# A change to a kernel

A Trainium2 kernel in raw Bass. Each change is traced through the code before it is run; then its result is given, and at the end why.

## The inputs

From the reference program:

~~~python
D_MODEL = 1024
BATCH = 1
SEQ = 512
DEPTH = 1
CTX_LEN = 256
GRID_W = 64
D_MIX = D_MODEL
POOL_WIDTH = D_MIX // 4
POOL_WINDOWS = (2, 4, 8, 16)
POOL_GROUP = POOL_WIDTH // len(POOL_WINDOWS)
ATTN_WIDTH = D_MIX - POOL_WIDTH
HEAD_DIM = 64
N_HEADS = ATTN_WIDTH // HEAD_DIM
N_KV_HEADS = 4
GQA_GROUP = N_HEADS // N_KV_HEADS
KV_WIDTH = N_KV_HEADS * HEAD_DIM
PROJ_WIDTH = POOL_WIDTH + ATTN_WIDTH + 2 * KV_WIDTH
Q_BLOCK = 128
ROPE_THETA = 10000.0
AXIS_DIM = HEAD_DIM // 2
N_EXPERTS = 64
TOP_K = 8
N_GROUPS = 8
TOPK_GROUPS = 4
EXPERT_FF = 256
SHARED_FF = 256
ROUTED_SCALE = 2.5
EXPERT_BLOCK = 256
ALPHA = (2.0 * DEPTH) ** 0.25
BETA = (8.0 * DEPTH) ** -0.25
LN_EPS = 1e-5
RMS_EPS = 1e-6
kernel_name = 'hybrid_pool_gqa_moe_dit_layer'
_drawn_inputs = setup_inputs
def setup_inputs(seed: int = 0) -> dict:
    key = jax.random.key(seed)
    ks = jax.random.split(key, 26)
    def nrm(k, shape, scale):
        return scale * jax.random.normal(k, shape, jnp.float32)
    Dm = D_MODEL
    return {
        'x': nrm(ks[0], (BATCH, SEQ, Dm), 1.0),
        'c': nrm(ks[1], (BATCH, Dm), 1.0),
        'ctx': nrm(ks[2], (BATCH, CTX_LEN, Dm), 1.0),
        'c_ctx': nrm(ks[3], (Dm,), 1.0),
        'w_mod': nrm(ks[4], (DEPTH, Dm, 6 * Dm), 0.5 * Dm ** -0.5),
        'b_mod': nrm(ks[5], (DEPTH, 6 * Dm), 0.02),
        'w_in': nrm(ks[6], (DEPTH, Dm, PROJ_WIDTH), Dm ** -0.5),
        'q_norm': 1.0 + nrm(ks[7], (DEPTH, HEAD_DIM), 0.05),
        'k_norm': 1.0 + nrm(ks[8], (DEPTH, HEAD_DIM), 0.05),
        'pool_w': nrm(ks[9], (DEPTH, len(POOL_WINDOWS), POOL_GROUP, POOL_GROUP), POOL_GROUP ** -0.5),
        'pool_scale': 1.0 + nrm(ks[10], (DEPTH, POOL_WIDTH), 0.05),
        'w_out': nrm(ks[11], (DEPTH, D_MIX, Dm), BETA * D_MIX ** -0.5),
        'ln1_g': 1.0 + nrm(ks[12], (DEPTH, Dm), 0.05),
        'ln1_b': nrm(ks[13], (DEPTH, Dm), 0.02),
        'w_router': nrm(ks[14], (DEPTH, Dm, N_EXPERTS), Dm ** -0.5),
        'router_bias': nrm(ks[15], (DEPTH, N_EXPERTS), 0.01),
        'w_gate': nrm(ks[16], (DEPTH, N_EXPERTS, Dm, EXPERT_FF), Dm ** -0.5),
        'w_up': nrm(ks[17], (DEPTH, N_EXPERTS, Dm, EXPERT_FF), Dm ** -0.5),
        'w_down': nrm(ks[18], (DEPTH, N_EXPERTS, EXPERT_FF, Dm), BETA * EXPERT_FF ** -0.5),
        'ws_gate': nrm(ks[19], (DEPTH, Dm, SHARED_FF), Dm ** -0.5),
        'ws_up': nrm(ks[20], (DEPTH, Dm, SHARED_FF), Dm ** -0.5),
        'ws_down': nrm(ks[21], (DEPTH, SHARED_FF, Dm), BETA * SHARED_FF ** -0.5),
        'ln2_g': 1.0 + nrm(ks[22], (DEPTH, Dm), 0.05),
        'ln2_b': nrm(ks[23], (DEPTH, Dm), 0.02),
    }
def setup_inputs(seed=0):
    import zlib
    import numpy as np
    out = dict(_drawn_inputs(seed))
    spreads = {}
    factors = {'ctx': 5.687,
     'c_ctx': 3.032,
     'q_norm': 8.0,
     'k_norm': 8.0,
     'pool_scale': 7.515,
     'ln2_b': 2.913}
    for name, (base, spread) in spreads.items():
        noise = np.random.default_rng([zlib.crc32(name.encode()), seed]).standard_normal(out[name].shape)
        drawn = base * np.exp(spread * noise) if base else spread * noise
        out[name] = __import__('jax').numpy.asarray(drawn.astype(out[name].dtype))
    for name, factor in factors.items():
        out[name] = (out[name] * factor).astype(out[name].dtype)
    return out
~~~

## The kernel

This version passes the check below. Parts that the changes do not touch are left out, as marked.

~~~python
from contextlib import ExitStack
import numpy as np
import concourse.bass as bass
from concourse import mybir
F32 = mybir.dt.float32
U32 = mybir.dt.uint32
I32 = mybir.dt.int32
ALU = mybir.AluOpType
ACT = mybir.ActivationFunctionType
AX = mybir.AxisListType.X
P = 128
D = 1024
SEQ = 512
CTX = 256
NT = SEQ // P
NC = CTX // P
# ... lines 17 to 19 left out
HD = 64
NH = 12
NKV = 4
GQ = NH // NKV
QW = NH * HD
KW = NKV * HD
PROJ = POOLW + QW + 2 * KW
KEYS = CTX + SEQ
KT = KEYS // P
# ... lines 29 to 47 left out
C_ID, C_IOTA, C_UT, C_IDM, C_SLOT = 0, 128, 640, 768, 772
# ... lines 49 to 51 left out
def constants():
# ... lines 53 to 59 left out
    ax = HD // 2
# ... lines 61 to 65 left out
    sin = np.repeat(np.sin(ang), 2, axis=-1)
    sin[:, 0::2] *= -1
    t[:, T_COS:T_COS + NT * HD] = cos.reshape(NT, P, HD).transpose(1, 0, 2).reshape(P, -1)
    t[:, T_SIN:T_SIN + NT * HD] = sin.reshape(NT, P, HD).transpose(1, 0, 2).reshape(P, -1)
    for g, w in enumerate(WINDOWS):
# ... lines 71 to 76 stand in the diff
    ctx = ExitStack()
    with ctx:
        def sb(name, cols, dt=F32):
            return ctx.enter_context(nc.sbuf_tensor(name, [P, cols], dt))
        def sem(name):
            return ctx.enter_context(nc.semaphore(name))
# ... lines 83 to 85 left out
        cm = sb("cm", 2048)
# ... lines 87 to 91 left out
        att = sb("att", 4608)
# ... lines 93 to 96 left out
        gains = sb("gains", 2 * HD)
# ... lines 98 to 104 left out
        negmax = sb("negmax", 2)
        rowsum = sb("rowsum", 2)
        recips = sb("recips", 2)
# ... lines 108 to 117 left out
        ident = con[:, C_ID:C_ID + P]
# ... lines 119 to 129 left out
        mixA = xm[:, 1024:4096].rearrange("p (c t) -> p c t", c=6)
# ... lines 131 to 134 left out
        cmT = cm[:, :].rearrange("p (c t) -> p c t", c=DC)
        hperm = cm[:, 0:1024]
        r_sc = cm[:, 1024:1280]
        r_sel = cm[:, 1280:1536]
        r_mask = cm[:, 1536:1792]
        posm = cm[:, 1792:2048]
        mrow = kq[0:2, 0:2048]
        brow_a = kq[0:1, 2048:4096]
        kT = kq[:, 0:3072].rearrange("p (h k) -> p h k", h=NKV)
        qT = kq[:, 3072:6144].rearrange("p (h t) -> p h t", h=6)
# ... lines 145 to 148 left out
        vall = vr[:, :].rearrange("p (k d) -> p k d", k=KT)
# ... lines 150 to 153 left out
        sg_t = pmix[:, 256:512]
        xT = [lnr[:, 0:1024], lnr[:, 1024:2048]]
        crow = att[:, 0:2048].rearrange("p (t d) -> p t d", t=NC)
        pU = att[:, 0:2 * UP].rearrange("p (c t) -> p c t", c=2)
        pS2 = att[:, 2 * UP:4 * UP].rearrange("p (c t) -> p c t", c=2)
# ... lines 159 to 165 stand in the diff
        ws_gu_flat = att[:, 0:4096]
        ws_gu = ws_gu_flat.rearrange("p (u c f) -> p u c f", u=2, c=DC)
        wrt_flat = tabs[:, 0:512]
        wrt = wrt_flat.rearrange("p (c e) -> p c e", c=DC)
        info = tabs[:, 512:1024].rearrange("p (t n) -> p t n", t=NT)
# ... lines 171 to 174 left out
        psum = ctx.enter_context(nc.psum_tensor("psum", [P, 8 * 512], F32))
        PS = [psum[:, 512 * b:512 * b + 512] for b in range(8)]
        PS3 = psum[:, :].rearrange("p (b n) -> p b n", b=8)
        ld_const, ld_temp, ld_c, ld_x, ld_ctx, ld_brow = (sem(n) for n in (
            "ld_const", "ld_temp", "ld_c", "ld_x", "ld_ctx", "ld_brow"))
        ld_wa = [sem(f"ld_wa{i}") for i in range(4)]
        ld_wb = [sem(f"ld_wb{i}") for i in range(2)]
        ld_wkv, ld_wqu, ld_small, ld_wout, ld_x2, ld_ln1, ld_ws, ld_ln2, ld_wr = (sem(n) for n in (
            "ld_wkv", "ld_wqu", "ld_small", "ld_wout", "ld_x2", "ld_ln1", "ld_ws", "ld_ln2", "ld_wr"))
        var_in, root_out = sem("var_in"), sem("root_out")
        ld_gu = [sem(f"ld_gu{i}") for i in range(4)]
        ld_dn = [sem(f"ld_dn{i}") for i in range(2)]
        ones_set, pw_zero = sem("ones_set"), sem("pw_zero")
        c_sigmoid, c_silu = sem("c_sigmoid"), sem("c_silu")
        moda_mm, moda_row, moda_tr, moda_col = sem("moda_mm"), sem("moda_row"), sem("moda_tr"), sem("moda_col")
        xtr, xtr_out = sem("xtr"), sem("xtr_out")
        xmod = sem("xmod")
        scaled, gemv, modb_mm, modb_out = sem("scaled"), sem("gemv"), sem("modb_mm"), sem("modb_out")
        tab_done = sem("tab_done")
        kv_mm, kv_sq, kv_v, kv_row, kv_tr, kv_tr_out, kv_free = (sem(n) for n in (
# ... lines 195 to 202 stand in the diff
            "sc_done", "masked", "pos_mm", "posm_done", "cnt_mm", "ov_col", "ov_tr", "ov_done"))
        sh_gu, sh_sig, sh_h, sh_tr, sh_hT, sh_dn, sh_ya, sh_yb, sh_pad = (sem(n) for n in (
            "sh_gu", "sh_sig", "sh_h", "sh_tr", "sh_hT", "sh_dn", "sh_ya", "sh_yb", "sh_pad"))
        sh_st = [sem("sh_st0"), sem("sh_st1")]
        sel_done, info_mm, idx_done, xg_zero, x_tr, xT_a, gu_mm, sig_done, h_done, h_tr, h_out, dn_mm, y_a, y_b = (
            sem(n) for n in ("sel_done", "info_mm", "idx_done", "xg_zero", "x_tr", "xT_a", "gu_mm",
                             "sig_done", "h_done", "h_tr", "h_out", "dn_mm", "y_a", "y_b"))
        gathered = [sem("gathered0"), sem("gathered1")]
        scattered = sem("scattered")
        ov_w, ov_sel, ov_info, ov_idx, ov_gat, ov_xtr, ov_xT, ov_gu, ov_sig, ov_h, ov_htr, ov_hT, ov_dn, ov_y, ov_scat = (
            sem("ov_" + n) for n in ("w", "sel", "info", "idx", "gat", "xtr", "xT", "gu", "sig", "h", "htr",
                                     "hT", "dn", "y", "scat"))
        ov_turn, row_moves = sem("ov_turn"), sem("row_moves")
        f_acc = [sem(f"f_acc{i}") for i in range(NT)]
        f_st, f_norm, f_out, f_stored = sem("f_st"), sem("f_norm"), sem("f_out"), sem("f_stored")
        dve_c, pool_c, hid_c, sid_c, ovd_c, att_c, f_in, f_mul, sc2_one = (sem(n) for n in (
# ... lines 219 to 235 left out
        def each_expert(eng, step):
            for e in range(4):
                step(e, e)
            with eng.Fori(0, ROUNDS) as i:
                for j in range(4):
                    step(i * 4 + (4 + j), j)
            for e in range(4 + 4 * ROUNDS, E):
# ... lines 243 to 248 stand in the diff
            sp.dma_start(cvec[:, 0:8], a["c"].rearrange("o (p k) -> p (o k)", k=DC)).then_inc(ld_c, 16)
            sp.dma_start(cvec[:, 8:16], a["c_ctx"].rearrange("(p k) -> p k", k=DC)).then_inc(ld_c, 16)
            sp.dma_start(wmod_a[0], wmod_v[:, 0, 0:2 * D]).then_inc(ld_wa[0], 16)
            sp.dma_start(xres[:, :].rearrange("p (t d) -> p t d", t=NT), x_v).then_inc(ld_x, 16)
            for k in range(1, 4):
# ... lines 254 to 257 left out
            sp.dma_start(gains[:, 0:HD], row_bcast("q_norm", 0, HD)).then_inc(ld_small, 16)
            sp.dma_start(gains[:, HD:2 * HD], row_bcast("k_norm", 0, HD)).then_inc(ld_small, 16)
# ... lines 260 to 263 left out
            for g in range(4):
                r, col = HD * (g % 2), P * (g // 2) + HD * (g % 2)
                sp.dma_start(pw[r:r + HD, col:col + HD], a["pool_w"][0, g]).then_inc(ld_small, 16)
# ... lines 267 to 282 left out
            sp.wait_ge(kv_mm, KT + NT)
# ... lines 284 to 286 left out
                sp.dma_start(gu_flat[s][:, 2048:4096], up_v[e]).then_inc(ld_gu[s], 16)
            sp.wait_ge(kv_tr, KT + NT)
            sp.dma_start(xrow, x_v).then_inc(ld_x2, 16)
            sp.dma_start(wrt_flat, wr_v).then_inc(ld_wr, 16)
# ... lines 291 to 298 stand in the diff
            sp.dma_start(ws_dn_flat, wsd_v).then_inc(ld_ws, 16)
            for t in range(NT):
                sp.wait_ge(hp_ready, t + 1)
                sp.dma_start(h_rows[P * t:P * t + P, :], hperm).then_inc(h_stored, 16)
# ... lines 303 to 316 left out
            def step(e, m):
                if not (is_int(e) and (e == 0 or e + 3 >= E)):
                    sp.wait_ge(gu_mm, e)
                    s = m % 4
                    sp.dma_start(gu_flat[s][:, 0:2048].rearrange("p (o n) -> p o n", o=1), gate_v[bass.ds(e + 3, 1)].rearrange("o p n -> p o n")).then_inc(ld_gu[s], 16)
                    sp.dma_start(gu_flat[s][:, 2048:4096].rearrange("p (o n) -> p o n", o=1), up_v[bass.ds(e + 3, 1)].rearrange("o p n -> p o n")).then_inc(ld_gu[s], 16)
                if not (is_int(e) and (e == 0 or e + 1 >= E)):
                    sp.wait_ge(dn_mm, e)
                    sp.dma_start(dn_flat[(m + 1) % 2].rearrange("p (o n) -> p o n", o=1), down_v[bass.ds(e + 1, 1)].rearrange("o p n -> p o n")).then_inc(ld_dn[(m + 1) % 2], 16)
            each_expert(sp, step)
# ... lines 327 to 329 left out
            with sp.Fori(0, MAXOVER) as j:
                with sp.If(j < n_over):
                    sp.wait_ge(ov_turn, j + 1)
                    ex = sp.value_load(ovcode[0:1, bass.ds(j, 1)], min_val=0, max_val=E - 1)
                    sp.dma_start(gu_flat[0][:, 0:2048].rearrange("p (o n) -> p o n", o=1), gate_v[bass.ds(ex, 1)].rearrange("o p n -> p o n")).then_inc(ov_w, 16)
                    sp.dma_start(gu_flat[0][:, 2048:4096].rearrange("p (o n) -> p o n", o=1), up_v[bass.ds(ex, 1)].rearrange("o p n -> p o n")).then_inc(ov_w, 16)
                    sp.dma_start(dn_flat[0].rearrange("p (o n) -> p o n", o=1), down_v[bass.ds(ex, 1)].rearrange("o p n -> p o n")).then_inc(ov_w, 16)
# ... lines 337 to 344 left out
        def _(pool):
# ... lines 346 to 369 left out
            inv = lnr[:, T_INV:T_INV + 2 * SEQ].rearrange("p (c t) -> p c t", c=2)
            lo = PAD
            pool.wait_ge(ld_temp, 16)
            for r, c, s in ((0, 0, pS2[:, 0]), (1, 0, pS4[:, 0]), (0, 1, pS8), (1, 1, pS16)):
# ... lines 374 to 379 stand in the diff
                if is_int(e) and e >= E:
                    return
                pool.wait_ge(idx_done, e + 1)
                if not (is_int(e) and e < 2):
                    pool.wait_ge(x_tr, e - 1)
                pool.sem_inc(row_moves, 1)
                nc.gpsimd.indirect_dma_start(out=xg[m % 2], out_offset=None, in_=h_rows,
                                             in_offset=bass.IndirectOffsetOnAxis(ap=gidx[:, m % 4:m % 4 + 1], axis=0),
                                             bounds_check=SEQ - 1, oob_is_err=False).then_inc(gathered[m % 2], 16)
            def scatter(e, m):
# ... lines 390 to 394 left out
                nc.gpsimd.indirect_dma_start(out=acc_rows,
                                             out_offset=bass.IndirectOffsetOnAxis(ap=sidx[:, m % 2:m % 2 + 1], axis=0),
# ... lines 397 to 402 left out
            def step(e, m):
                gather(e + 2, m + 2)
                if not (is_int(e) and e == 0):
                    scatter(e - 1, m - 1 + 4)
            each_expert(pool, step)
# ... lines 408 to 412 left out
            with pool.Fori(0, MAXOVER) as j:
                with pool.If(j < n_over):
                    pool.wait_ge(ov_idx, j + 1)
                    pool.sem_inc(row_moves, 1)
                    nc.gpsimd.indirect_dma_start(out=xg[0], out_offset=None, in_=h_rows,
                                                 in_offset=bass.IndirectOffsetOnAxis(ap=gidx[:, 0:1], axis=0),
# ... lines 419 to 421 left out
                    nc.gpsimd.indirect_dma_start(out=acc_rows,
                                                 out_offset=bass.IndirectOffsetOnAxis(ap=sidx[:, 0:1], axis=0),
# ... lines 424 to 428 left out
            for t in range(NT):
                pool.wait_ge(f_norm, t + 1)
                pool.wait_ge(ld_ln2, 32)
                nc.gpsimd.tensor_tensor(xm[:, D * t:D * t + D], xm[:, D * t:D * t + D], ln2[:, 0:D], ALU.mult).then_inc(f_mul, 1)
        @block.scalar
        def _(act):
            act.wait_ge(ld_c, 32)
            nc.scalar.activation(csig[:, :], cvec[:, :], ACT.Sigmoid).then_inc(c_sigmoid, 1)
            for g in range(12):
                act.wait_ge(xtr, g + 1)
                ps = PS[4 + g % 4]
                if g < 8:
                    nc.scalar.activation(xmT[:, g, :], ps[:, :], ACT.Copy).then_inc(xtr_out, 1)
                else:
                    nc.scalar.activation(cmT[:, 2 * (g - 8):2 * (g - 8) + 2, :], ps[:, :].rearrange("p (c t) -> p c t", c=2),
                                         ACT.Copy).then_inc(xtr_out, 1)
            def k_out(j):
                act.wait_ge(kv_tr, j + 1)
                nc.scalar.activation(kT[:, :, P * j:P * j + P], PS[4 + j % 2].rearrange("p (h k) -> p h k", h=NKV),
                                     ACT.Copy).then_inc(kv_tr_out, 1)
            def q_out(i):
                act.wait_ge(kv_tr, KT + i + 1)
                for h in range(2):
                    nc.scalar.activation(qT[:, 3 * h:3 * h + 3, P * i:P * i + P],
                                         PS[4 + h][:, 0:384].rearrange("p (h t) -> p h t", h=3), ACT.Copy).then_inc(kv_tr_out, 1)
# ... lines 454 to 458 left out
            def scale_wmod(k):
# ... lines 460 to 462 left out
                nc.scalar.activation(wmod_b[k % 2], wmod_b[k % 2], ACT.Copy,
                                     scale=csil[:, 2 * k:2 * k + 1]).then_inc(scaled, 1)
            for j in range(KT):
                act.wait_ge(kv_mm, j + 1)
# ... lines 467 to 469 left out
                nc.scalar.activation(vall[:, j, :], PS[j % 2][:, KW:2 * KW], ACT.Copy).then_inc(kv_v, 1)
# ... lines 471 to 475 left out
            for c in range(2):
                act.wait_ge(u_mm, c + 1)
                nc.scalar.activation(pU[:, c, PAD:PAD + SEQ], PS[6 + c], ACT.Copy).then_inc(u_out, 1)
                if c == 0:
                    k_out(KT - 1)
            scale_wmod(4)
            for i in range(NT):
                act.wait_ge(kv_mm, KT + i + 1)
                act.wait_ge(kv_row, KT + i)
# ... lines 485 to 489 left out
                root(stat[:, 12:12 + NH])
                if 5 + i < DC:
                    scale_wmod(5 + i)
            for q in range(8):
                act.wait_ge(modb_mm, q + 1)
                nc.scalar.activation(bc[:, 512 * q:512 * q + 512], PS[6 + q % 2], ACT.Copy).then_inc(modb_out, 1)
            act.wait_ge(ld_small, 16 * 9)
            act.wait_ge(pool_mm, 2)
# ... lines 498 to 521 stand in the diff
                    nc.scalar.activation(hT[:, 4 * g:4 * g + 4, P * t:P * t + P],
                                         PS[2 + g].rearrange("p (c t) -> p c t", c=4), ACT.Copy).then_inc(hT_out, 1)
            root(bnw[:, 15:16])
            for t in range(NT):
                hT_copy(t)
# ... lines 527 to 529 left out
            act.wait_ge(kv_row, KT + NT)
# ... lines 531 to 537 left out
            for t in range(NT):
# ... lines 539 to 543 left out
                nc.scalar.activation(ysb[t % 2][:, 0:512], PS[4], ACT.Copy).then_inc(sh_ya, 1)
            def xT_copy(e, m):
# ... lines 546 to 549 left out
                for g in range(2):
                    act.wait_ge(x_tr, e + 1)
                    nc.scalar.activation(xT[m % 2][:, 512 * g:512 * g + 512], PS[2 + g], ACT.Copy).then_inc(xT_a, 1)
            def y_copy(e, m):
# ... lines 554 to 559 left out
                nc.scalar.activation(ysb[m % 2][:, 0:512], PS[4], ACT.Copy).then_inc(y_a, 1)
            xT_copy(0, 0)
            def step(e, m):
                xT_copy(e + 1, m + 1)
                act.wait_ge(gu_mm, e + 1)
                if not (is_int(e) and e == 0):
                    act.wait_ge(h_done, e)
                nc.scalar.activation(sg_t, PS[m % 2][:, 0:FF], ACT.Sigmoid).then_inc(sig_done, 1)
                if not (is_int(e) and e == 0):
                    y_copy(e - 1, m + 3)
            each_expert(act, step)
# ... lines 571 to 574 left out
            with act.Fori(0, MAXOVER) as j:
                with act.If(j < n_over):
                    act.wait_ge(ov_turn, j + 1)
                    act.wait_ge(ov_xtr, j + 1)
                    for g in range(2):
                        nc.scalar.activation(xT[0][:, 512 * g:512 * g + 512], PS[2 + g], ACT.Copy).then_inc(ov_xT, 1)
# ... lines 581 to 583 left out
                    nc.scalar.activation(ysb[0][:, 0:512], PS[4], ACT.Copy).then_inc(ov_y, 1)
# ... lines 585 to 590 left out
        def _(pe):
            mm = nc.tensor.matmul
            tr = nc.tensor.transpose
# ... lines 594 to 626 left out
            for q in range(4):
                last = mm(PS[q][0:2, :], ones[0:1, 0:2], brow_a[:, 512 * q:512 * q + 512], start=False, stop=True)
# ... lines 629 to 631 left out
            for i in range(16):
                last = tr(PS[4][:, 2 * i:2 * i + 2], mrow[:, P * i:P * i + P], ident[0:2, 0:2])
            last.then_inc(moda_tr, 1)
            def k_transposes(j):
# ... lines 636 to 640 left out
                for h in range(NKV):
                    last = tr(PS[4 + j % 2][:, P * h:P * h + P], st_r[:, P * h:P * h + P], ident)
                last.then_inc(kv_tr, 1)
            def q_transposes(i):
                pe.wait_ge(kv_row, KT + i + 1)
                pe.wait_ge(kv_tr_out, KT + 2 * i)
                for h in range(6):
                    last = tr(PS[4 + h // 3][:, P * (h % 3):P * (h % 3) + P], st_r[:, P * h:P * h + P], ident)
                last.then_inc(kv_tr, 1)
            pe.wait_ge(ld_wkv, 16)
            for j in range(KT):
# ... lines 652 to 656 left out
                for k in range(DC):
                    if j == 0:
                        pe.wait_ge(xmod, k + 1)
                    if j == NC:
                        pe.wait_ge(xmod, DC + k + 1)
                    lhs = cmT[:, k, P * j:P * j + P] if j < NC else xmT[:, k, P * (j - NC):P * (j - NC) + P]
                    last = mm(PS[j % 2], lhs, win[:, k, 1024:PROJ], start=(k == 0), stop=(k == DC - 1))
                last.then_inc(kv_mm, 1)
# ... lines 665 to 667 left out
            for c in range(2):
                for k in range(DC):
                    last = mm(PS[6 + c], win[:, k, P * c:P * c + P], xmT[:, k, :], start=(k == 0), stop=(k == DC - 1))
                last.then_inc(u_mm, 1)
                if c == 0:
                    k_transposes(KT - 1)
            for i in range(NT):
                if i < 2:
                    pe.wait_ge(kv_v, KT - 1 + i)
                    pe.wait_ge(kv_sq, KT - 1 + i)
                    pe.wait_ge(kv_row, KT - 1 + i)
                else:
                    pe.wait_ge(kv_row, KT + i - 1)
                for k in range(DC):
                    mm(PS[i % 2], xmT[:, k, P * i:P * i + P], win[:, k, 256:768], start=(k == 0), stop=(k == DC - 1))
                for k in range(DC):
                    last = mm(PS[2 + i % 2][:, 0:256], xmT[:, k, P * i:P * i + P], win[:, k, 768:1024], start=(k == 0), stop=(k == DC - 1))
                last.then_inc(kv_mm, 1)
# ... lines 686 to 689 left out
            for q in range(8):
                if q >= 2:
                    pe.wait_ge(modb_out, q - 1)
                mm(PS[6 + q % 2], ones[:, :], bc[:, 512 * q:512 * q + 512], start=True, stop=True).then_inc(modb_mm, 1)
            pe.wait_ge(modb_out, 8)
            pe.wait_ge(pooled, 1)
            pe.wait_ge(ld_small, 16 * 9)
            for c in range(2):
                mm(PS[6 + c], pw[:, P * c:P * c + P], mixP[:, c, :], start=True, stop=True).then_inc(pool_mm, 1)
# ... lines 699 to 745 stand in the diff
                    pe.wait_ge(mix_read, t - 1)
                b = 4 * (t % 2)
                for q in range(2):
                    for c in range(DC):
                        lhs = mixP[:, c, P * t:P * t + P] if c < 2 else mixA[:, c - 2, P * t:P * t + P]
                        last = mm(PS[b + q], lhs, wout[:, c, 512 * q:512 * q + 512], start=(c == 0), stop=(c == DC - 1))
                last.then_inc(out_mm, 1)
            def h_transposes(t):
# ... lines 754 to 756 left out
                for g in range(2):
                    for i in range(4):
                        c = 4 * g + i
                        last = tr(PS[2 + g][:, P * i:P * i + P], hperm[:, P * c:P * c + P], ident)
                    last.then_inc(hp_tr, 1)
            def logits(t):
# ... lines 763 to 765 left out
                for c in range(DC):
                    last = mm(PS[7][:, E * t:E * t + E], hT[:, c, P * t:P * t + P], wrt[:, c, :], start=(c == 0), stop=(c == DC - 1))
# ... lines 768 to 774 left out
            def swiglu_in(bank, lhs, w):
                for c in range(DC):
                    last = mm(PS[bank].rearrange("p (u f) -> p u f", u=2), lhs(c), w[:, :, c, :], start=(c == 0), stop=(c == DC - 1))
                return last
            def swiglu_out(lhs, w):
                for q in range(2):
                    for c in range(2):
                        last = mm(PS[4 + q], lhs[:, P * c:P * c + P], w[:, c, 512 * q:512 * q + 512], start=(c == 0), stop=(c == 1))
                return last
            def positions():
                pe.wait_ge(masked, 1)
                for t in range(NT):
                    for s in range(t + 1):
                        last = mm(PS[7][:, E * t:E * t + E], con[:, C_UT:C_UT + P] if s == t else ones[:, :],
                                  r_mask[:, E * s:E * s + E], start=(s == 0), stop=(s == t))
                for s in range(NT):
                    last = mm(PS[7][:, 4 * E:5 * E], ones[:, :], r_mask[:, E * s:E * s + E], start=(s == 0), stop=(s == NT - 1))
# ... lines 792 to 798 left out
            def shared_out(t):
# ... lines 800 to 802 left out
                for c in range(2):
                    last = tr(PS[6][:, P * c:P * c + P], hrow[t % 2][:, P * c:P * c + P], ident)
# ... lines 805 to 820 left out
            tr(PS[7][0:1, P:2 * P], ovc[:, 1:2], ident).then_inc(ov_tr, 1)
# ... lines 822 to 864 left out
            def step(e, m):
                row_transposes(e + 1, m + 1)
                list_info(e + 2, m + 2)
                if not (is_int(e) and e == 0):
                    hidden_transposes(e - 1, m + 3)
                pe.wait_ge(xT_a, e * 2 + 2)
                pe.wait_ge(ld_gu[(m + 1) % 4], slot_count(e, m, 32))
                if not (is_int(e) and e < 2):
                    pe.wait_ge(h_done, e - 1)
                swiglu_in(m % 2, lambda c: xT[m % 2][:, P * c:P * c + P], gu_w[(m + 1) % 4]).then_inc(gu_mm, 1)
                if not (is_int(e) and e == 0):
                    down(e - 1, m + 3)
# ... lines 877 to 906 left out
        def _(dve):
# ... lines 908 to 915 left out
            V.tensor_tensor(csv, cvec[:, :].rearrange("p (w k) -> p w k", w=2), csig[:, :].rearrange("p (w k) -> p w k", w=2),
                            ALU.mult).then_inc(c_silu, 1)
# ... lines 918 to 921 left out
            for s in range(2):
                g = gains[:, HD * s:HD * s + HD].rearrange("p (o i w) -> p o i w", o=1, w=2)
                sc = HD ** -0.5 if s == 0 else 1.0
                for o in range(2):
                    tv = tabs[:, 512 * s + 256 * o:512 * s + 256 * o + 256].rearrange("p (t i w) -> p t i w", t=NT, w=2)
                    src = sinv if o else cosv
                    for w in range(2):
                        gw = g[:, :, :, (w + o) % 2].to_broadcast([P, NT, HD // 2])
                        V.scalar_tensor_tensor(tv[:, :, :, w], src[:, :, :, w], sc, gw, ALU.mult, ALU.mult).then_inc(tab_done, 1)
# ... lines 931 to 938 left out
            for k in range(DC):
                V.tensor_scalar(cmT[:, k, :], cmT[:, k, :], mc[:, 1, k, 1:2], mc[:, 0, k, 1:2], ALU.mult, ALU.add).then_inc(xmod, 1)
            for k in range(DC):
                V.tensor_scalar(xmT[:, k, :], xmT[:, k, :], mc[:, 1, k, 0:1], mc[:, 0, k, 0:1], ALU.mult, ALU.add).then_inc(xmod, 1)
            dve.wait_ge(tab_done, 8)
            norms = [0]
            def rstd(heads):
                ss, ms, rs = stat[:, 0:heads], stat[:, 12:12 + heads], stat[:, 24:24 + heads]
                link(V.tensor_reduce(ss, st_q[:, 0:HD * heads].rearrange("p (h d) -> p h d", d=HD), AX, ALU.add))
                V.tensor_scalar(ms, ss, 1.0 / HD, RMS_EPS, ALU.mult, ALU.add).then_inc(var_in, 1)
                norms[0] += 1
                dve.wait_ge(root_out, norms[0])
                link(V.reciprocal(rs, ms))
                return rs
            def rotate(heads, s, t):
                nv = st_n[:, 0:HD * heads].rearrange("p (h i w) -> p h i w", h=heads, w=2)
                bv = st_b[:, 0:HD * heads].rearrange("p (h i w) -> p h i w", h=heads, w=2)
                C = tabs[:, 512 * s + HD * t:512 * s + HD * t + HD]
                S = tabs[:, 512 * s + 256 + HD * t:512 * s + 256 + HD * t + HD].rearrange("p (o i w) -> p o i w", o=1, w=2)
                V.tensor_tensor(st_a[:, 0:HD * heads].rearrange("p (h d) -> p h d", h=heads), st_n[:, 0:HD * heads].rearrange("p (h d) -> p h d", h=heads),
                                C.rearrange("p (o d) -> p o d", o=1).to_broadcast([P, heads, HD]), ALU.mult).then_inc(dve_c, 1)
                for w in range(2):
                    V.tensor_tensor(bv[:, :, :, w], nv[:, :, :, 1 - w], S[:, :, :, w].to_broadcast([P, heads, HD // 2]),
                                    ALU.mult).then_inc(dve_c, 1)
                n[0] += 3
                dve.wait_ge(dve_c, n[0])
            for j in range(KT):
# ... lines 966 to 968 left out
                link(V.tensor_tensor(st_n[:, 0:KW].rearrange("p (h d) -> p h d", h=NKV), PS[j % 2][:, 0:KW].rearrange("p (h d) -> p h d", h=NKV),
                                     rs.rearrange("p (h o) -> p h o", o=1).to_broadcast([P, NKV, HD]), ALU.mult))
                if j:
                    dve.wait_ge(kv_tr, j)
                if j < NC:
                    for r in range(2):
                        last = V.tensor_tensor(dup[:, :, r, :], st_n[:, 0:KW].rearrange("p (h d) -> p h d", h=NKV),
                                               gains[:, HD:2 * HD].rearrange("p (o d) -> p o d", o=1).to_broadcast([P, NKV, HD]), ALU.mult)
# ... lines 977 to 980 left out
                else:
                    rotate(NKV, 1, j - NC)
# ... lines 983 to 987 left out
                            n[0] += 1
                    last.then_inc(kv_row, 1)
                dve.wait_ge(kv_row, j + 1)
                dve.wait_ge(dve_c, n[0])
# ... lines 992 to 997 stand in the diff
                rb = rstd(NH).rearrange("p (h o) -> p h o", o=1)
                link(V.tensor_tensor(st_n[:, 0:512].rearrange("p (h d) -> p h d", h=8), PS[i % 2].rearrange("p (h d) -> p h d", h=8),
                                     rb[:, 0:8, :].to_broadcast([P, 8, HD]), ALU.mult))
                link(V.tensor_tensor(st_n[:, 512:768].rearrange("p (h d) -> p h d", h=4), PS[2 + i % 2][:, 0:256].rearrange("p (h d) -> p h d", h=4),
                                     rb[:, 8:12, :].to_broadcast([P, 4, HD]), ALU.mult))
                rotate(NH, 0, i)
                dve.wait_ge(kv_tr, KT + i)
                V.tensor_tensor(st_r, st_a, st_b, ALU.add).then_inc(kv_row, 1)
# ... lines 1006 to 1039 stand in the diff
            dve.wait_ge(ld_x2, 16)
            dve.wait_ge(ld_ln1, 32)
            def norm_stats(row):
                for h in range(2):
                    V.bn_stats(bnw[:, 6 * h:6 * h + 6], row[:, 512 * h:512 * h + 512]).then_inc(dve_c, 1)
# ... lines 1045 to 1050 left out
                link(V.reciprocal(bnw[:, 14:15], bnw[:, 15:16]))
            for t in range(NT):
# ... lines 1053 to 1057 left out
                V.tensor_tensor(lnA.rearrange("p (b n) -> p b n", b=2), PS3[:, b:b + 2, :], g1.rearrange("p (b n) -> p b n", b=2),
                                ALU.mult).then_inc(mix_read, 1)
                dve.wait_ge(mix_read, t + 1)
                link(V.scalar_tensor_tensor(xr, xr, ALPHA, lnA, ALU.mult, ALU.add))
                norm_stats(xr)
                link(V.tensor_scalar(xr, xr, bnw[:, 12:13], bnw[:, 14:15], ALU.subtract, ALU.mult))
                link(V.tensor_tensor(xr, xr, lnr[:, 0:D], ALU.mult))
                link(V.tensor_tensor(xr, xr, lnr[:, D:2 * D], ALU.add))
                link(V.tensor_tensor(lnA, xr, sc2, ALU.mult))
# ... lines 1067 to 1092 left out
            link(V.tensor_scalar(gs16[:, :, 0:NG], gmk[:, :, 0:NG], MARK / 3, -BIG, ALU.is_lt, ALU.mult))
# ... lines 1094 to 1103 left out
            link(V.tensor_tensor(r_sel, r_sc, r_mask, ALU.mult))
            link(V.tensor_reduce(rsm[:, 0:4], r_sel.rearrange("p (t e) -> p t e", t=NT), AX, ALU.add))
            link(V.reciprocal(rsm[:, 4:8], rsm[:, 0:4]))
            link(V.tensor_scalar(rsm[:, 8:12], rsm[:, 4:8], RSCALE, None, ALU.mult))
            link(V.tensor_tensor(inf[:, :, :, 1], r_sel.rearrange("p (t e) -> p t e", t=NT),
                                 rsm[:, 8:12].rearrange("p (t o) -> p t o", o=1).to_broadcast([P, NT, E]), ALU.mult))
            link(V.tensor_copy(inf[:, :, :, 0], con[:, C_IDM:C_IDM + NT].rearrange("p (t o) -> p t o", o=1).to_broadcast([P, NT, E])))
            def times_up(row, ps):
                return V.tensor_tensor(row.rearrange("p (c q) -> p q c", c=2), gw_t.rearrange("p (q c) -> p q c", c=2),
                                       ps[:, FF:2 * FF].rearrange("p (q c) -> p q c", c=2), ALU.mult)
# ... lines 1114 to 1129 left out
            V.scalar_tensor_tensor(posm, PS[7][:, 0:NT * E], 1.0, r_mask, ALU.add, ALU.mult).then_inc(posm_done, 1)
# ... lines 1131 to 1151 left out
            V.tensor_scalar(xres[:, :], xres[:, :], ALPHA, None, ALU.mult).then_inc(dve_c, 1)
# ... lines 1153 to 1168 left out
            def hidden(e, m):
                dve.wait_ge(gu_mm, e + 1)
                dve.wait_ge(sig_done, e + 1)
                V.scalar_tensor_tensor(gw_t, PS[m % 2][:, 0:FF], iw[:, 2 * m + 1:2 * m + 2], sg_t, ALU.mult, ALU.mult).then_inc(hid_c, 1)
# ... lines 1173 to 1177 left out
            def rows_out(e, m):
# ... lines 1179 to 1184 left out
                V.tensor_scalar(tcol[:, m % 2:m % 2 + 1], iw[:, 2 * m:2 * m + 1], 0.0, con[:, C_SLOT:C_SLOT + 1], ALU.is_ge, ALU.mult).then_inc(sid_c, 1)
# ... lines 1186 to 1192 left out
            def step(e, m):
                select(e + 2, m + 2)
                if not (is_int(e) and e == 0):
                    hidden_T(e - 1, m + 3)
                indices(e + 2, m + 2)
                hidden(e, m)
                if not (is_int(e) and e == 0):
                    rows_out(e - 1, m + 3)
# ... lines 1201 to 1206 left out
            with dve.Fori(0, MAXOVER) as j:
                with dve.If(j < n_over):
# ... lines 1209 to 1218 left out
                    V.tensor_scalar(tcol[:, 0:1], iw[:, 0:1], 0.0, con[:, C_SLOT:C_SLOT + 1], ALU.is_ge, ALU.mult).then_inc(ovd_c, 1)
# ... lines 1220 to 1223 left out
                    V.scalar_tensor_tensor(gw_t, PS[0][:, 0:FF], iw[:, 1:2], sg_t, ALU.mult, ALU.mult).then_inc(ovd_c, 1)
# ... lines 1225 to 1230 left out
            def final_in(t):
# ... lines 1232 to 1237 left out
                V.scalar_tensor_tensor(fb[:, 2 * t + 1:2 * t + 2], bnw[:, 12:13], -1.0, bnw[:, 14:15], ALU.mult, ALU.mult).then_inc(f_in, 1)
# ... lines 1239 to 1263 left out
~~~

## The check

Each version is built for the chip and then run in the instruction-level simulator with its race detector on. The run must end, and the outputs must be finite and agree with the reference within bounds. A version can fail by a data race, a semaphore race, a deadlock, NaN or inf, wrong values, a read of memory that it has not written, or a refusal by the build. The simulator fills memory that was never written with NaN and refuses most reads of bytes that still belong to an earlier tile.

## Change 1, to the kernel above

~~~diff
--- before.py
+++ after.py
@@ -71,6 +71,17 @@
         n = np.clip(pos + w - w // 2, 0, SEQ) - np.clip(pos - w // 2, 0, SEQ)
         t[HD * (g % 2):HD * (g % 2) + HD, T_INV + SEQ * (g // 2):T_INV + SEQ * (g // 2) + SEQ] = 1.0 / n
     return a, t
+class Tile:
+    def __init__(self, i, off):
+        self.i, self.off = i, off
+    def __call__(self, per, c):
+        return self.i * per + (self.off * per + c)
+    @property
+    def cols(self):
+        return bass.ds(self(P, 0), P)
+    @property
+    def before(self):
+        return Tile(self.i, self.off - 1)
 def build(nc, a, consts, tempc, out):
     h_rows = nc.dram_tensor("h_rows", [SEQ, D], F32, kind="Internal").ap()
     acc_rows = nc.dram_tensor("acc_rows", [SEQ + P, D], F32, kind="Internal").ap()
@@ -159,7 +170,7 @@
         pS4 = att[:, 4 * UP:6 * UP].rearrange("p (c t) -> p c t", c=2)
         pS8 = att[:, 6 * UP:7 * UP]
         pS16 = att[:, 7 * UP:8 * UP]
-        qcur = att[:, 0:768].rearrange("p (h t) -> p h t", h=6)
+        qcur = cm[:, 0:NH * P].rearrange("p (h t) -> p h t", h=NH)
         prob = [att[:, 768 + 768 * i:1536 + 768 * i] for i in range(2)]
         prT = [att[:, 2304 + 768 * i:3072 + 768 * i].rearrange("p (k q) -> p k q", k=KT) for i in range(2)]
         arow = att[:, 3840:4608]
@@ -195,8 +206,8 @@
             "kv_mm", "kv_sq", "kv_v", "kv_row", "kv_tr", "kv_tr_out", "kv_free"))
         u_mm, u_out, u_pad, pooled, pool_mm, pool_out = (sem(n) for n in (
             "u_mm", "u_out", "u_pad", "pooled", "pool_mm", "pool_out"))
-        q_cur, scored, maxed, exped, ptr, ptr_a, ptr_b, pv_mm, o_row, atr, atr_out = (sem(n) for n in (
-            "q_cur", "scored", "maxed", "exped", "ptr", "ptr_a", "ptr_b", "pv_mm", "o_row", "atr", "atr_out"))
+        q_cur, q_zero, scored, maxed, exped, ptr, ptr_a, ptr_b, pv_mm, o_row, atr, atr_out = (sem(n) for n in (
+            "q_cur", "q_zero", "scored", "maxed", "exped", "ptr", "ptr_a", "ptr_b", "pv_mm", "o_row", "atr", "atr_out"))
         out_mm, mix_read, ln1_done, hp_ready, hp_tr, hT_out, h_stored, log_mm = (sem(n) for n in (
             "out_mm", "mix_read", "ln1_done", "hp_ready", "hp_tr", "hT_out", "h_stored", "log_mm"))
         sc_done, masked, pos_mm, posm_done, cnt_mm, ov_col, ov_tr, ov_done = (sem(n) for n in (
@@ -243,6 +254,11 @@
                 step(e, e % 4)
         def is_int(e):
             return isinstance(e, int)
+        def each_tile(eng, step):
+            step(Tile(0, 0), True, False)
+            with eng.Fori(0, NT - 2) as i:
+                step(Tile(i, 1), False, False)
+            step(Tile(0, NT - 1), False, True)
         @block.sync
         def _(sp):
             sp.dma_start(con[:, :], consts).then_inc(ld_const, 16)
@@ -291,8 +307,7 @@
             sp.wait_ge(pooled, 1)
             sp.dma_start(lnr[:, 0:D], row_bcast("ln1_g", 0, D)).then_inc(ld_ln1, 16)
             sp.dma_start(lnr[:, D:2 * D], row_bcast("ln1_b", 0, D)).then_inc(ld_ln1, 16)
-            sp.wait_ge(atr_out, 2 * NT)
-            sp.wait_ge(atr, 2 * NT)
+            sp.wait_ge(atr_out, NH // 2 * NT)
             sp.wait_ge(o_row, NH * NT)
             sp.dma_start(ws_gu_flat[:, 0:2048], wsg_v).then_inc(ld_ws, 16)
             sp.dma_start(ws_gu_flat[:, 2048:4096], wsu_v).then_inc(ld_ws, 16)
@@ -374,6 +389,11 @@
                 rs = slice(HD * r, HD * r + HD)
                 link(nc.gpsimd.tensor_tensor(mixP[rs, c, :], s[rs, lo:lo + SEQ], inv[rs, c, :], ALU.mult))
             nc.gpsimd.tensor_tensor(mixP[:, :, :], mixP[:, :, :], pU[:, :, lo:lo + SEQ], ALU.subtract).then_inc(pooled, 1)
+            with pool.Fori(0, NT - 1) as t:
+                for u in range(NH):
+                    r = HD * (u % 2)
+                    pool.wait_ge(scored, t * NH + (u + 1))
+                    nc.gpsimd.tensor_copy(qcur[r:r + HD, u, :], qT[r:r + HD, u // 2, bass.ds(t * P + P, P)]).then_inc(q_cur, 1)
             pool.wait_ge(h_stored, 16 * NT)
             pool.wait_ge(xg_zero, 2)
             def gather(e, m):
@@ -498,24 +518,30 @@
             for c in range(2):
                 nc.scalar.activation(mixP[:, c, :], PS[6 + c], ACT.Copy, scale=pscale[:, c:c + 1]).then_inc(pool_out, 1)
             q_out(NT - 1)
-            with act.Fori(0, NT) as t:
+            def pair_out(at, pair):
+                act.wait_ge(atr, at(NH // 2, pair + 1))
+                nc.scalar.activation(mixA[:, pair, at.cols], PS[6 + pair % 2][:, 128:256], ACT.Copy).then_inc(atr_out, 1)
+            def act_tile(at, first, last):
                 for u in range(NH):
-                    act.wait_ge(maxed, t * NH + (u + 1))
-                    if u >= 2:
-                        act.wait_ge(ptr, t * (2 * NH) + 2 * (u - 1))
-                        act.wait_ge(o_row, t * NH + (u - 1))
                     w = u % 2
+                    act.wait_ge(maxed, at(NH, u + 1))
+                    if not (first and u < 2):
+                        act.wait_ge(ptr, at(2 * NH, 2 * (u - 1)))
+                        act.wait_ge(o_row, at(NH, u - 1))
                     nc.scalar.activation(prob[w].rearrange("p (b k) -> p b k", b=2), PS3[:, 2 * w:2 * w + 2, 0:384], ACT.Exp,
                                          bias=negmax[:, w:w + 1], accum_out=rowsum[:, w:w + 1]).then_inc(exped, 1)
-                    act.wait_ge(ptr, t * (2 * NH) + (2 * u + 1))
-                    if u >= 2:
-                        act.wait_ge(pv_mm, t * NH + (u - 1))
+                    act.wait_ge(ptr, at(2 * NH, 2 * u + 1))
+                    if not (first and u < 2):
+                        act.wait_ge(pv_mm, at(NH, u - 1))
                     nc.scalar.activation(prT[w][:, 0:3, :], PS[4][:, 0:384].rearrange("p (k q) -> p k q", k=3),
                                          ACT.Copy).then_inc(ptr_a, 1)
-                for h in range(2):
-                    act.wait_ge(atr, t * 2 + (h + 1))
-                    nc.scalar.activation(mixA[:, 3 * h:3 * h + 3, bass.ds(t * P, P)],
-                                         PS[4 + h][:, 0:384].rearrange("p (k q) -> p k q", k=3), ACT.Copy).then_inc(atr_out, 1)
+                    if u % 2 and u >= 3:
+                        pair_out(at, (u - 3) // 2)
+                    if u == 1 and not first:
+                        pair_out(at.before, NH // 2 - 1)
+                if last:
+                    pair_out(at, NH // 2 - 1)
+            each_tile(act, act_tile)
             def hT_copy(t):
                 for g in range(2):
                     act.wait_ge(hp_tr, 2 * t + g + 1)
@@ -699,47 +725,58 @@
             q_transposes(NT - 1)
             pe.wait_ge(pool_out, 2)
             pe.wait_ge(kv_tr_out, KT + 2 * NT)
-            with pe.Fori(0, NT) as t:
-                pe.wait_ge(q_cur, t + 1)
-                def scores(u):
-                    if u >= 2:
-                        pe.wait_ge(exped, t * NH + (u - 1))
-                    r = HD * (u % 2)
-                    for b in range(2):
-                        last = mm(PS[2 * (u % 2) + b][:, 0:384], qcur[r:r + HD, u // 2, :],
-                                  kT[r:r + HD, u // GQ, 384 * b:384 * b + 384], start=True, stop=True)
-                    last.then_inc(scored, 1)
-                def prob_transposes(u):
-                    pe.wait_ge(exped, t * NH + (u + 1))
-                    for b in range(2):
-                        if u:
-                            pe.wait_ge((ptr_a, ptr_b)[b], t * NH + u)
-                        for k in range(3):
-                            last = tr(PS[4 + b][:, P * k:P * k + P], prob[u % 2][:, P * (3 * b + k):P * (3 * b + k) + P], ident)
-                        last.then_inc(ptr, 1)
-                def values(u):
-                    pe.wait_ge(ptr_a, t * NH + (u + 1))
-                    pe.wait_ge(ptr_b, t * NH + (u + 1))
-                    if u >= 2:
-                        pe.wait_ge(o_row, t * NH + (u - 1))
-                    v = HD * (u // GQ)
-                    for k in range(KT):
-                        last = mm(PS[6 + u % 2][:, 0:HD], prT[u % 2][:, k, :], vall[:, k, v:v + HD], start=(k == 0), stop=(k == KT - 1))
-                    last.then_inc(pv_mm, 1)
-                scores(0)
+            def scores(at, u, first):
+                pe.wait_ge(q_cur, NH if first else at(NH, u + 1))
+                if not (first and u < 2):
+                    pe.wait_ge(exped, at(NH, u - 1))
+                for b in range(2):
+                    last = mm(PS[2 * (u % 2) + b][:, 0:384], qcur[:, u, :], kT[:, u // GQ, 384 * b:384 * b + 384],
+                              start=True, stop=True)
+                last.then_inc(scored, 1)
+            def prob_transposes(at, u, first):
+                pe.wait_ge(exped, at(NH, u + 1))
+                for b in range(2):
+                    if not (first and u == 0):
+                        pe.wait_ge((ptr_a, ptr_b)[b], at(NH, u))
+                    for k in range(3):
+                        last = tr(PS[4 + b][:, P * k:P * k + P], prob[u % 2][:, P * (3 * b + k):P * (3 * b + k) + P], ident)
+                    last.then_inc(ptr, 1)
+            def values(at, u, first):
+                pe.wait_ge(ptr_a, at(NH, u + 1))
+                pe.wait_ge(ptr_b, at(NH, u + 1))
+                if not (first and u < 2):
+                    pe.wait_ge(o_row, at(NH, u - 1))
+                v = HD * (u // GQ)
+                for k in range(KT):
+                    last = mm(PS[6 + u % 2][:, 0:HD], prT[u % 2][:, k, :], vall[:, k, v:v + HD], start=(k == 0), stop=(k == KT - 1))
+                last.then_inc(pv_mm, 1)
+            def pair_transpose(at, pair, first):
+                pe.wait_ge(o_row, at(NH, 2 * pair + 2))
+                if not (first and pair < 2):
+                    pe.wait_ge(atr_out, at(NH // 2, pair - 1))
+                tr(PS[6 + pair % 2][:, 128:256], arow[:, P * pair:P * pair + P], ident).then_inc(atr, 1)
+            def pe_tile(at, first, last):
+                if first:
+                    scores(at, 0, True)
                 for u in range(NH):
                     if u + 1 < NH:
-                        scores(u + 1)
+                        scores(at, u + 1, first)
+                    elif not last:
+                        scores(Tile(at.i, at.off + 1), 0, False)
                     if u:
-                        values(u - 1)
-                    prob_transposes(u)
-                values(NH - 1)
-                pe.wait_ge(o_row, t * NH + NH)
-                for h in range(2):
-                    for k in range(3):
-                        last = tr(PS[4 + h][:, P * k:P * k + P], arow[:, P * (3 * h + k):P * (3 * h + k) + P], ident)
-                    last.then_inc(atr, 1)
-                pe.wait_ge(atr_out, t * 2 + 2)
+                        values(at, u - 1, first)
+                    elif not first:
+                        values(at.before, NH - 1, False)
+                    prob_transposes(at, u, first)
+                    if u % 2 and u >= 3:
+                        pair_transpose(at, (u - 3) // 2, first)
+                    if u == 1 and not first:
+                        pair_transpose(at.before, NH // 2 - 1, False)
+                if last:
+                    values(at, NH - 1, False)
+                    pair_transpose(at, NH // 2 - 1, False)
+            each_tile(pe, pe_tile)
+            pe.wait_ge(atr_out, NH // 2 * NT)
             pe.wait_ge(ld_wout, 16)
             def out_proj(t):
                 if t >= 2:
@@ -992,6 +1029,8 @@
             dve.wait_ge(xtr_out, 12)
             V.memset(pU[:, :, 0:PAD], 0.0).then_inc(u_pad, 1)
             V.memset(pU[:, :, PAD + SEQ:UP], 0.0).then_inc(u_pad, 1)
+            dve.wait_ge(kv_mm, NC)
+            V.memset(qcur, 0.0).then_inc(q_zero, 1)
             for i in range(NT):
                 dve.wait_ge(kv_sq, KT + i + 1)
                 dve.wait_ge(kv_v, KT + i + 1)
@@ -1006,34 +1045,45 @@
                 dve.wait_ge(kv_row, KT + i + 1)
             dve.wait_ge(kv_tr_out, KT + 2 * NT)
             dve.wait_ge(pooled, 1)
-            with dve.Fori(0, NT) as t:
-                V.tensor_copy(qcur, qT[:, :, bass.ds(t * P, P)]).then_inc(q_cur, 1)
-                def row_max(u):
-                    dve.wait_ge(scored, t * NH + (u + 1))
-                    if u >= 2:
-                        dve.wait_ge(exped, t * NH + (u - 1))
-                    w = u % 2
-                    V.tensor_reduce(negmax[:, w:w + 1], PS3[:, 2 * w:2 * w + 2, 0:384], mybir.AxisListType.XY, ALU.max,
-                                    negate=True).then_inc(maxed, 1)
-                def out_row(u):
-                    w = u % 2
-                    dve.wait_ge(pv_mm, t * NH + (u + 1))
-                    V.reciprocal(recips[:, 0:1], rowsum[:, w:w + 1]).then_inc(att_c, 1)
-                    dve.wait_ge(att_c, t * NH + (u + 1))
-                    V.tensor_scalar(arow[:, HD * u:HD * u + HD], PS[6 + w][:, 0:HD], recips[:, 0:1], None, ALU.mult).then_inc(o_row, 1)
-                def half_b(u):
-                    dve.wait_ge(ptr, t * (2 * NH) + (2 * u + 2))
-                    if u >= 2:
-                        dve.wait_ge(pv_mm, t * NH + (u - 1))
-                    V.tensor_copy(prT[u % 2][:, 3:6, :], PS[5][:, 0:384].rearrange("p (k q) -> p k q", k=3)).then_inc(ptr_b, 1)
-                row_max(0)
+            for r in range(2):
+                dve.wait_ge(q_zero, 1)
+                V.tensor_copy(qcur[HD * r:HD * r + HD].rearrange("p (h r) t -> p r h t", r=2)[:, r], qT[HD * r:HD * r + HD, :, 0:P]).then_inc(q_cur, NH // 2)
+            def row_max(at, u, first):
+                dve.wait_ge(scored, at(NH, u + 1))
+                if not (first and u < 2):
+                    dve.wait_ge(exped, at(NH, u - 1))
+                w = u % 2
+                V.tensor_reduce(negmax[:, w:w + 1], PS3[:, 2 * w:2 * w + 2, 0:384], mybir.AxisListType.XY, ALU.max,
+                                negate=True).then_inc(maxed, 1)
+            def out_row(at, u, first):
+                w = u % 2
+                dve.wait_ge(pv_mm, at(NH, u + 1))
+                V.reciprocal(recips[:, w:w + 1], rowsum[:, w:w + 1]).then_inc(att_c, 1)
+                dve.wait_ge(att_c, at(NH, u + 1))
+                if not first:
+                    dve.wait_ge(atr, at(NH // 2, u // 2 + 1 - NH // 2))
+                V.tensor_scalar(arow[:, HD * u:HD * u + HD], PS[6 + w][:, 0:HD], recips[:, w:w + 1], None, ALU.mult).then_inc(o_row, 1)
+            def half_b(at, u, first):
+                dve.wait_ge(ptr, at(2 * NH, 2 * u + 2))
+                if not (first and u < 2):
+                    dve.wait_ge(pv_mm, at(NH, u - 1))
+                V.tensor_copy(prT[u % 2][:, 3:6, :], PS[5][:, 0:384].rearrange("p (k q) -> p k q", k=3)).then_inc(ptr_b, 1)
+            def dve_tile(at, first, last):
+                if first:
+                    row_max(at, 0, True)
                 for u in range(NH):
                     if u + 1 < NH:
-                        row_max(u + 1)
+                        row_max(at, u + 1, first)
+                    elif not last:
+                        row_max(Tile(at.i, at.off + 1), 0, False)
                     if u:
-                        out_row(u - 1)
-                    half_b(u)
-                out_row(NH - 1)
+                        out_row(at, u - 1, first)
+                    elif not first:
+                        out_row(at.before, NH - 1, False)
+                    half_b(at, u, first)
+                if last:
+                    out_row(at, NH - 1, False)
+            each_tile(dve, dve_tile)
             dve.wait_ge(modb_out, 8)
             g1, sh2, sc2, g2 = (bc[:, D * i:D * i + D] for i in range(4))
             link(V.tensor_scalar(sc2, sc2, 1.0, None, ALU.add))
~~~

### Trace

1. The diff, in order.
   - `Tile` and `each_tile`: affine counts, tile 0 peeled, `Fori(0, NT - 2)` for tiles 1 and 2, tile 3 peeled.
   - `qcur`: moves from `att[:, 0:768]` to `cm[:, 0:1536]`, 12 heads of 128 columns.
   - New semaphore `q_zero`.
   - Sync: the `atr_out` target becomes 24 and the `atr` wait goes.
   - Pool: copies queries of tiles 1 to 3 into `qcur`.
   - Scalar: `pair_out` reads `PS[6 + pair % 2][:, 128:256]` into `mixA`.
   - PE: full-height `scores`; `pair_transpose` writes banks 6 and 7; tiles are chained.
   - DVE: memset of `qcur`, two first copies with increments of 6, `recips` by parity, an `atr` wait in `out_row`.

2. Counts of `Tile`. `at(per, c)` gives `i*per + (off*per + c)`. Tile 0 gives c; the loop gives 12+c and 24+c for per = 12; the last tile gives 36+c. `Tile(at.i, at.off + 1)` from the second trip gives 36+c, which is tile 3. `at.before` from the first trip gives c, which is tile 0.

3. Space and life of `qcur`. `cm` has 2048 columns and 1536 are used. Is `cmT` still being read at the memset? PE reads it only for j < 2, and `dve.wait_ge(kv_mm, NC)` waits for 2. `hperm` takes the same columns after attention, behind `out_mm`, and PE issues that after the last scores. No overlap remains.

4. The operand of `scores`. Head u has its rows at `64*(u%2)` and the memset leaves the other 64 rows zero. `kT` holds K in both halves, because `dup` writes r = 0 and 1, so the other half contributes zero times a finite number. The view `(h r)` selected at r gives heads 2h+r, shape [64, 6, 128], equal to `qT[64r:64r+64, :, 0:P]`. The values are right.

5. `q_cur` counts. DVE adds 6 twice, giving 12. PE waits for 12 in tile 0. Pool at t = 0, u = 0 waits `scored` 1, which follows that wait, so its increments cannot stand in for the DVE ones. It raises the count to 13, which `scores` of tile 1, u = 0 awaits. Last trip: t = 2, u = 11 gives 48, awaited by tile 3. Pool overwrites head u only after its earlier `scored`. The Trainium skill lists compute semaphores as incremented by 1, so the 6 is a small doubt about the build; it names no refusal. Pool touches only SBUF, and the zero halves are left alone.

6. Score banks 0 to 3. Tile 1, u = 0 waits `exped` 11, meaning global head 10 has been read. `row_max` waits the same before it replaces `negmax[0]`. Exp waits `o_row` 11 before it replaces `rowsum[0]`. These close across the tile border.

7. `arow` reuse. In tile 1, `out_row(0)` waits `atr` 6+0+1-6 = 1, pair 0 of tile 0. Heads 10 and 11 wait 6, and PE makes that transpose at u = 1 of tile 1, before those heads. For `at.before` from tile 1 the target is 0 when u = 11, harmless since nothing was in head 11's columns of `arow` earlier. No cycle appears. The removed Sync wait on `atr` is implied by 24 in `atr_out`.

8. Banks 6 and 7 now carry two things: `values` writes columns 0:64 and `pair_transpose` writes columns 128:256. Bytes are disjoint, but the Trainium skill's PSUM page says ordering must be by bank and quadrant, and that two engines on different columns of one bank collide. Both accesses span all 128 partitions. Each crossing therefore needs an order.

9. PE at u = 3 of tile 0: `scores(4)`, `values(2)` into bank 6, `prob_transposes(3)`, then `pair_transpose(0)` into bank 6. DVE at its step 3: `row_max(4)`, `out_row(2)` reading `PS[6][:, 0:64]`, `half_b(3)`. Does the transpose wait for `out_row(2)`? Its line is `pe.wait_ge(o_row, at(NH, 2 * pair + 2))`, which is 2, satisfied by heads 0 and 1. `out_row(2)` raises `o_row` to 3.

10. Could another wait give that order? `prob_transposes(3)` needs `exped` 4 and `ptr_a`, `ptr_b` 3. `ptr_b` 3 comes from `half_b(2)`, which DVE issues before `out_row(2)`. `exped` 4 needs `maxed` 4 (`row_max(3)`, DVE step 2) and `o_row` 2. None includes `o_row` 3. In reverse, `out_row(2)` waits `pv_mm` 3 and `att_c` 3, neither of which comes after the transpose. So the PE write of bank 6 and the DVE read of bank 6 are unordered, and both become ready soon after `values(2)`. The suspicion stands.

11. ACT beside PE. At u = 5, `pair_transpose(1)` writes bank 7 and ACT runs `pair_out(1)` after its `ptr_a` increment to 6. PE then runs `values(5)` into bank 7, waiting `ptr_a` 6, `ptr_b` 6 and `o_row` 4. `pair_out(1)` comes after that `ptr_a` increment, so the ACT read and PE write of bank 7 are unordered too. For the even pair 0, `values(4)` waits `ptr_a` 5, issued after `pair_out(0)` on ACT, which closes that PE side.

12. ACT beside DVE. `pair_out(0)` reads bank 6 after `atr` 1, and `out_row(2)` reads bank 6 with no wait on `atr` in tile 0. The skill counts reads against reads as a collision. This repeats the pattern of step 9 in every tile; the `atr` wait in later tiles refers to the previous tile's pair only.

13. Weighing. Values, counts, tile borders and memory life close. The increment of 6 leaves a slight chance of a build refusal. The unordered accesses to banks 6 and 7 occur already in tile 0, at u = 3, and again throughout. The forecast is a PSUM bank conflict reported as a data race, first between `pair_transpose(0)` and `out_row(2)` or the ACT copy beside them. A detector that judged only overlapping bytes would miss it, which is the remaining chance of a pass.

Verdict before the run: it fails with a data race (chance of passing: 12 in 100).

### Result

The version failed with a data race.

~~~text
PsumBankConflict: PSUM bank conflict (core 0): DVE READ(psum) and the earlier PE WRITE(psum) both use PSUM bank 6, partitions 0-31, and nothing orders them: the earlier instruction is PE instruction #339 and engine DVE is only synchronized with PE instructions through #332.
Prior Instruction I-2024 :  PE Matmult wait:S[o_row]>=2 out=[dt.float32@psum_set+3200:[[4096, 128], [1, 128]]] in=[dt.float32@con_set:[[773, 128], [1, 128]], dt.float32@att_set+3840:[[4608, 128], [1, 128]]] start_tensor_calc=True stop_tensor_calc=True is_transpose=True tile_size=(128, 128) tile_position=(0, 0)  update:S[atr]++1
Current Instruction I-4075 : DVE TensorScalarPtr wait:S[att_chain]>=3 out=[dt.float32@att_set+3968:[[4608, 128], [1, 64]]] in=[dt.float32@psum_set+3072:[[4096, 128], [1, 64]], dt.float32@recips_set:[[2, 128], [1, 1]]] op0=AluOpType.mult reverse0=False op1=AluOpType.bypass reverse1=False apply_transpose=False is_tensor_scalar_addr=False is_scalar_tensor_tensor=False is_tensor_tensor_scan=False negate_second_output=False  update:S[o_row]++1
~~~

## Trying a fix

Step 9 found it: the prior instruction is `pair_transpose(0)`, waiting `o_row` 2 and writing columns 128:256 of bank 6; the current one is `out_row(2)`, waiting `att_chain` 3 and reading column 0. Steps 11 and 12 name the scalar copies. All three engines need one bank order.

~~~diff
--- before.py
+++ after.py
@@ -521,5 +521,5 @@
             def pair_out(at, pair):
                 act.wait_ge(atr, at(NH // 2, pair + 1))
-                nc.scalar.activation(mixA[:, pair, at.cols], PS[6 + pair % 2][:, 128:256], ACT.Copy).then_inc(atr_out, 1)
+                nc.scalar.activation(mixA[:, pair, at.cols], PS[7][:, 128:256], ACT.Copy).then_inc(atr_out, 1)
             def act_tile(at, first, last):
                 for u in range(NH):
@@ -745,4 +745,6 @@
                 pe.wait_ge(ptr_a, at(NH, u + 1))
                 pe.wait_ge(ptr_b, at(NH, u + 1))
+                if u % 2 and not (first and u < 2):
+                    pe.wait_ge(atr_out, at(NH // 2, u // 2))
                 if not (first and u < 2):
                     pe.wait_ge(o_row, at(NH, u - 1))
@@ -753,7 +755,7 @@
             def pair_transpose(at, pair, first):
                 pe.wait_ge(o_row, at(NH, 2 * pair + 2))
-                if not (first and pair < 2):
-                    pe.wait_ge(atr_out, at(NH // 2, pair - 1))
-                tr(PS[6 + pair % 2][:, 128:256], arow[:, P * pair:P * pair + P], ident).then_inc(atr, 1)
+                if not (first and pair == 0):
+                    pe.wait_ge(atr_out, at(NH // 2, pair))
+                tr(PS[7][:, 128:256], arow[:, P * pair:P * pair + P], ident).then_inc(atr, 1)
             def pe_tile(at, first, last):
                 if first:
~~~

In bank 7, `pair_transpose` follows `out_row` of its odd head through `o_row`, and the next odd `values` waits for `pair_out` through `atr_out`. Bank 6 holds only `values`. Targets such as 1 for head 3 and 6 for head 1 of tile 1 name transposes already issued, so no cycle appears. The risk is a hidden fault elsewhere, such as in the `qcur` copies or a left-out line; a pass is likely. Chance of passing: 85 in 100.

The patched version passed the check.

The run confirms, in the simulator and not on a chip, that the race on bank 6 is gone and no other fault shows. The patch cures it by keeping pair results in bank 7. The current instruction in the message reads columns 0:64 of bank 6, not column 0 alone. The alternating pair bank is given up, and `values` of odd heads now waits for an earlier pair's copy. The `atr_out` wait in `pair_transpose` repeats that order. No run tested the hunks alone.

## Why change 1 failed

The deciding rule is in the Trainium skill's PSUM page: engines are kept apart per bank and quadrant, not per byte. Before the change the row transposes went to banks 4 and 5 after all twelve heads, and PE waited for both copies. A chip would be harmed when the accesses overlap: the skill measured a collision error for a TensorE write against a VectorE read, even on disjoint columns, and mostly wrong data for colliding readers.

The trace in hindsight. Steps 8 to 10 decided it, down to the two instructions involved.

Step 11's second fault, ACT's `pair_out(1)` against `values(5)` in bank 7, holds on the code but was not reported, since the run stopped at the first conflict. Step 12's pair, ACT and DVE both reading bank 6, also holds and was not reported. The patched version closes the first with the `atr_out` wait in `values` and removes the second by keeping pairs out of bank 6.

Step 5's doubt about `then_inc(q_cur, NH // 2)` is settled for the build and the simulator, because the patched version keeps that line. The pass does not settle it for the chip. Step 3's claim that `hperm` is written behind `out_mm` rested in part on left-out DVE lines. Step 4's reading of `dup` covers only j < NC, though the old `scores`, which read both halves of `kT`, supports its conclusion.

To carry over. When a change puts a second result into spare columns of a PSUM bank already in use, list every engine's access to that bank and find a wait ordering each crossing of two engines in the same quadrant, because a wait that only covers the new operand's data, here `o_row` 2, need not cover the bank's current reader.
